# A change to a kernel

A Trainium2 kernel in Tile. Each change is traced through the code before it is run; then its result is given, and at the end why.

## The inputs

From the reference program:

~~~python
D_MODEL = 1024
BATCH = 1
SEQ = 512
DEPTH = 2
N_A = DEPTH // 2
N_B = DEPTH - N_A
EPS = 1e-6
D_FF = ((8 * D_MODEL + 3 * 256 - 1) // (3 * 256)) * 256
SSM_EXPAND = 2
D_INNER = SSM_EXPAND * D_MODEL
SSM_HEADDIM = 64
SSM_HEADS = D_INNER // SSM_HEADDIM
SSM_STATE = 128
SSM_GROUPS = 4
SSM_HPG = SSM_HEADS // SSM_GROUPS
CONV_W = 4
SSD_CHUNK = 256
D_XBC = D_INNER + 2 * SSM_GROUPS * SSM_STATE
D_SSM_IN = D_INNER + D_XBC + SSM_HEADS
NSA_HEADS = 16
NSA_KV_HEADS = 4
NSA_GROUP = NSA_HEADS // NSA_KV_HEADS
NSA_HEAD_DIM = 64
CMP_BLOCK = 32
CMP_STRIDE = 16
CMP_HIDDEN = 256
SEL_BLOCK = 64
N_SEL = 16
WINDOW = 512
Q_BLOCK = 128
N_BRANCH = 3
D_NSA_Q = NSA_HEADS * NSA_HEAD_DIM + NSA_HEADS * N_BRANCH
D_KV = 6 * NSA_KV_HEADS * NSA_HEAD_DIM
ROPE_THETA = 500000.0
ROT_DIMS = NSA_HEAD_DIM // 4
kernel_name = "yoco_mamba2_nsa_hybrid"
~~~

The reference program's inputs, by name, type and shape:

~~~text
x: float32 [1, 512, 1024]
c: float32 [1, 1024]
mod_w: float32 [2, 1024, 6144]
mod_b: float32 [2, 6144]
norm_pre_mix: float32 [2, 1024]
norm_post_mix: float32 [2, 1024]
norm_pre_ffn: float32 [2, 1024]
norm_post_ffn: float32 [2, 1024]
ffn_w_in: float32 [2, 1024, 5632]
ffn_w_out: float32 [2, 2816, 1024]
ssm_w_in: float32 [1, 1024, 5152]
ssm_conv_w: float32 [1, 4, 3072]
ssm_conv_b: float32 [1, 3072]
ssm_dt_bias: float32 [1, 32]
ssm_a_log: float32 [1, 32]
ssm_d: float32 [1, 32]
ssm_norm: float32 [1, 2048]
ssm_w_out: float32 [1, 2048, 1024]
kv_norm: float32 [1024]
kv_mod_w: float32 [1024, 2048]
kv_mod_b: float32 [2048]
w_kv: float32 [1024, 1536]
cmp_pos_k: float32 [32, 64]
cmp_w1_k: float32 [2048, 256]
cmp_w2_k: float32 [256, 64]
cmp_pos_v: float32 [32, 64]
cmp_w1_v: float32 [2048, 256]
cmp_w2_v: float32 [256, 64]
nsa_w_q: float32 [1, 1024, 1072]
nsa_w_o: float32 [1, 1024, 1024]
~~~

## The kernel

This version passes the check below. Parts that the changes do not touch are left out, as marked.

~~~python
from contextlib import ExitStack
import numpy as np
import concourse.bass as bass
import concourse.tile as tile
from concourse import mybir
from concourse._compat import with_exitstack
F32 = mybir.dt.float32
F32R = mybir.dt.float32r
BF16 = mybir.dt.bfloat16
I32 = mybir.dt.int32
AF = mybir.ActivationFunctionType
OP = mybir.AluOpType
AX = mybir.AxisListType
P = 128
S = 512
D = 1024
DFF = 2816
KD = D // P
KF = DFF // P
DI = 2048
KI = DI // P
EPS = 1e-6
NEG = -1.0e30
N_ACC = 2
MODS_SSM = (0, 0, 0, 4, 8)
MODS_FFN = (3, 4)
MODS_BEHIND = (40, 41, 42)
PLAIN = 5
FULL = [slice(0, S)]
HALVES = [slice(0, S // 2), slice(S // 2, S)]
def run(steps):
    for _ in steps:
        pass
class Weights:
    def __init__(self, kern, dram, start=0):
        self.kern, self.dram = kern, dram
        self.unit, self.skip, self.left = start // 8, start % 8, 0
        self.queue = []
    def prefetch(self):
        self.queue.append(self.kern.split_unit(self.dram[self.unit]))
        self.unit += 1
    def next(self, count=1):
        if self.left == 0:
            if not self.queue:
                self.prefetch()
            self.hi, self.lo = self.queue.pop(0)
            self.left, self.skip = 8 - self.skip, 0
        i = 8 - self.left
        self.left -= count
        assert self.left >= 0
        return (self.hi[:, i * P:(i + count) * P], self.lo[:, i * P:(i + count) * P])
    def held(self):
        assert self.left == 0
        hi, lo = self.kern.split_unit(self.dram[self.unit], held=True)
        self.unit += 1
        return [(hi[:, i * P:(i + 1) * P], lo[:, i * P:(i + 1) * P]) for i in range(8)]
class Late:
    def __init__(self, kern):
        self.kern, self.flat, self.made = kern, [], {}
    def add(self, x):
        self.flat.append(x)
    def __len__(self):
        return len(self.flat)
    def __getitem__(self, k):
        if k not in self.made:
            m = self.kern.big(dt=F32R)
            self.kern.split(m[:, 0], m[:, 1], self.flat[k])
            self.made[k] = (m[:, 0], m[:, 1])
        return self.made[k]
class Kernel:
    def __init__(self, ctx, tc, a):
        self.tc, self.nc, self.a = tc, tc.nc, a
        pool = lambda name, bufs=1, **kw: ctx.enter_context(tc.tile_pool(name=name, bufs=bufs, **kw))
        self.const = pool("const")
        self.rawp = pool("rawp", 4)
        self.wp = pool("wp", 6)
        self.t2 = pool("t2", 8)
        self.b4 = pool("b4", 33)
        self.small = pool("small", 2)
        self.psum = pool("psum", 3, space=bass.MemoryType.PSUM)
        self.dram = pool("dram", 1, space=bass.MemoryType.DRAM)
    def acc(self):
        return self.psum.tile([P, 512], F32, name="acc", bufs=N_ACC)
    def seg(self):
        return self.psum.tile([P, 512], F32, name="seg", bufs=6 - N_ACC)
    def banks(self, n, i=0):
        if n == 2:
            return [self.acc(), self.acc()] if i == 0 else [self.seg(), self.seg()]
        return [self.acc() for _ in range(min(n, N_ACC))] + [self.seg() for _ in range(n - N_ACC)]
    def mi(self):
        return self.psum.tile([P, 512], F32, name="mi", bufs=2)
    def tmp(self, shape=(P, 512), dt=F32):
        return self.t2.tile(list(shape), dt, name="t2")
    def big(self, shape=(P, 2, 512), dt=F32):
        return self.b4.tile(list(shape), dt, name="b4")
    def split(self, hi, lo, src, bias=None):
        nc = self.nc
        if bias is None:
            nc.scalar.activation(hi, src, AF.Copy)
            nc.vector.tensor_tensor(out=lo, in0=src, in1=hi.bitcast(F32), op=OP.subtract)
        else:
            nc.scalar.activation(hi, src, AF.Identity, bias=bias)
            nc.vector.scalar_tensor_tensor(out=lo, in0=src, scalar=bias, in1=hi.bitcast(F32),
                                           op0=OP.add, op1=OP.subtract)
    def split_unit(self, dram, held=False):
        nc = self.nc
        raw = self.rawp.tile([P, 1024], F32, name="raw")
        nc.sync.dma_start(raw, dram)
        if held:
            hi, lo = self.big((P, 1024), F32R), self.big((P, 1024), F32R)
        else:
            hi, lo = (self.wp.tile([P, 1024], F32R, name="w") for _ in range(2))
        self.split(hi, lo, raw)
        return hi, lo
    def mm3(self, ps, wh, wl, xh, xl, start, stop, more=False):
        nc = self.nc
        nc.tensor.matmul(ps, wh, xh, start=start, stop=False, skip_group_check=more)
        nc.tensor.matmul(ps, wh, xl, start=False, stop=False, skip_group_check=more)
        nc.tensor.matmul(ps, wl, xh, start=False, stop=stop, skip_group_check=more)
    def linear(self, weights, x, ps=None):
        ps = self.acc() if ps is None else ps
        for k, (xh, xl) in enumerate(x):
            wh, wl = weights.next()
            self.mm3(ps, wh, wl, xh, xl, k == 0, k == len(x) - 1)
        return ps
    def product(self, ps, x, w, start):
        for k in range(4):
            ks = slice(k * P, (k + 1) * P)
            self.mm3(ps, w[:, 0, ks], w[:, 1, ks], x[k][0], x[k][1], start and k == 0, k == 3, more=True)
    def factors(self, h, x, ks):
        nc = self.nc
        part = lambda k0, sl: [(h[k][0][:, sl], h[k][1][:, sl]) for k in range(k0 + ks, k0 + ks + 2)]
        for name, k0, sl in (("a11", 0, HALVES[0]), ("a12", 4, HALVES[0]), ("a22", 4, HALVES[1])):
            x.setdefault(name, []).extend(part(k0, sl))
        u = {}
        for name, k0, sl in (("11", 0, HALVES[0]), ("21", 0, HALVES[1]), ("22", 4, HALVES[1]), ("12", 4, HALVES[0])):
            u[name] = self.tmp((P, 2, 256))
            for k, (hi, lo) in enumerate(part(k0, sl)):
                nc.vector.tensor_tensor(out=u[name][:, k], in0=hi.bitcast(F32), in1=lo.bitcast(F32), op=OP.add)
        s1, s2, s3 = (self.tmp((P, 2, 256)) for _ in range(3))
        nc.vector.tensor_tensor(out=s1, in0=u["21"], in1=u["22"], op=OP.add)
        nc.vector.tensor_tensor(out=s2, in0=s1, in1=u["11"], op=OP.subtract)
        nc.vector.tensor_tensor(out=s3, in0=u["11"], in1=u["21"], op=OP.subtract)
        nc.gpsimd.tensor_tensor(out=u["12"], in0=u["12"], in1=s2, op=OP.subtract)
        def done(name, s):
            t = self.big((P, 2, 2, 256), F32R)
            self.split(t[:, 0], t[:, 1], s)
            x.setdefault(name, []).extend((t[:, 0, k], t[:, 1, k]) for k in range(2))
        done("s2", s2)
        done("s3", s3)
        done("s1", s1)
        yield
        done("s4", u["12"])
    def rights(self, dram, i):
        nc = self.nc
        xr, yr = (self.rawp.tile([P, 1024], F32, name="raw") for _ in range(2))
        nc.sync.dma_start(xr, dram[i])
        nc.sync.dma_start(yr, dram[i + 1])
        b11, b12, b21, b22 = xr[:, 0:512], xr[:, 512:1024], yr[:, 0:512], yr[:, 512:1024]
        t1, t2, t3, t4 = (self.st.tile([P, 512], F32, name="st") for _ in range(4))
        nc.gpsimd.tensor_tensor(out=t1, in0=b12, in1=b11, op=OP.subtract)
        nc.gpsimd.tensor_tensor(out=t2, in0=b22, in1=t1, op=OP.subtract)
        nc.gpsimd.tensor_tensor(out=t3, in0=b22, in1=b12, op=OP.subtract)
        nc.gpsimd.tensor_tensor(out=t4, in0=b21, in1=t2, op=OP.subtract)
        out = {}
        for name, src in (("b11", b11), ("b21", b21), ("t2", t2), ("t3", t3), ("t1", t1), ("b22", b22), ("t4", t4)):
            out[name] = (lambda src=src: self.split_half(src))
        return out
    def seven(self, dram, units, x, done, first):
        nc = self.nc
        late = None
        for i in list(units) + [None]:
            if i is not None:
                w = first if i == units[0] else self.rights(dram, i)
                one, two = self.acc(), self.seg()
                pa, pb = self.tmp(), self.tmp((P, 256))
                b1, b2, b3 = one[:, 0:256], two[:, 0:256], two[:, 256:512]
                self.product(b1, x["a11"], w["b11"](), True)
                nc.scalar.activation(pa[:, 0:256], b1, AF.Copy)
                self.product(b3, x["a12"], w["b21"](), True)
                nc.vector.tensor_tensor(out=pa[:, 0:256], in0=pa[:, 0:256], in1=b3, op=OP.add)
            if late is not None:
                j, lw, l1, l2, la, lb = late
                self.product(l1, x["s4"], lw["b22"](), False)
                self.product(l2, x["a22"], lw["t4"](), False)
                nc.vector.tensor_tensor(out=la[:, 256:512], in0=la[:, 256:512], in1=l2, op=OP.add)
                done(j, la, lb, l1)
                late = None
            if i is not None:
                self.product(b1, x["s2"], w["t2"](), False)
                nc.scalar.activation(pa[:, 256:512], b1, AF.Copy)
                self.product(b2, x["s3"], w["t3"](), True)
                self.product(b1, x["s1"], w["t1"](), False)
                nc.scalar.activation(pb, b1, AF.Copy)
                nc.vector.tensor_tensor(out=pb, in0=pb, in1=b2, op=OP.add)
                late = (i, w, b1, b2, pa, pb)
    def split_half(self, src):
        w = self.wp.tile([P, 2, 512], F32R, name="w")
        self.split(w[:, 0], w[:, 1], src)
        return w
    def linear_start(self, weights, x, count, parts):
        pss = self.banks(count)
        ws = [weights.held() for _ in range(count)]
        for sl in parts:
            for ps, w in zip(pss, ws):
                for k, (xh, xl) in enumerate(x):
                    self.mm3(ps[:, sl], w[k][0], w[k][1], xh[:, sl], xl[:, sl], k == 0, k == len(x) - 1)
        return pss
    def mod(self, n, behind=False):
        nc = self.nc
        raw = self.rawp.tile([P, 1024], F32, name="raw")
        nc.sync.dma_start(raw, self.a["mod"][n])
        i = nc.vector.scalar_tensor_tensor(out=raw, in0=raw, scalar=1.0, in1=self.cs, op0=OP.mult, op1=OP.mult,
                                           accum_out=self.modc[:, n:n + 1])
        if behind:
            self.tc.keep_in_program_order(i)
        nc.vector.tensor_tensor(out=self.modc[:, n:n + 1], in0=self.modc[:, n:n + 1],
                                in1=self.col("mod_b", n), op=OP.add)
    def mod_cols(self, first):
        return self.modc[:, first:first + KD]
    def col(self, name, i=0, n=1):
        o = VEC[name][0] + i
        return self.vec[:, o:o + n]
    def scale_cols(self, gain, mod0, plus):
        o = self.const.tile([P, KD], F32, name=f"sc_{gain[0]}_{gain[1]}")
        self.nc.vector.scalar_tensor_tensor(out=o, in0=self.mod_cols(mod0), scalar=float(plus),
                                            in1=self.col(gain[0], gain[1], KD), op0=OP.add, op1=OP.mult)
        return o
    def rsqrt(self, sums, n):
        nc = self.nc
        w = sums.shape[-1]
        v = self.small.tile([P, 4], F32, name="v")[:, 0:w]
        nc.vector.tensor_scalar(v, sums, -0.5 / n, -0.5 * EPS, op0=OP.mult, op1=OP.add)
        y0 = self.small.tile([P, 4], I32, name="y0")[:, 0:w]
        nc.vector.tensor_scalar(y0, v.bitcast(I32), -0.5, 519526879.0, op0=OP.mult, op1=OP.add)
        y = y0.bitcast(F32)
        t = self.small.tile([P, 4], F32, name="t")[:, 0:w]
        for i in range(3):
# ... lines 239 to 244 left out
            y2 = self.small.tile([P, 4], F32, name="y2")[:, 0:w]
# ... lines 246 to 248 left out
    def rstd(self, sums, n):
        nc = self.nc
        ps = self.mi()
        for t in range(4):
            nc.tensor.matmul(ps[:, t:t + 1], sums[:, t * P:(t + 1) * P], self.ones[:, 0:1], start=True, stop=True)
        y = self.rsqrt(ps[:, 0:4], n)
        ps = self.mi()
        for t in range(4):
            nc.tensor.transpose(ps[:, t * P:(t + 1) * P], y[:, t:t + 1].to_broadcast([P, P]), self.ident)
        return ps
    def unit_rows(self, x, out):
        nc = self.nc
        n = len(x)
        s = self.small.tile([P, 4], F32, name="sx", bufs=4)[:, 0:n]
# ... lines 263 to 274 left out
    def turned(self, xn, k, count=1):
        ps = self.mi()
        n = len(xn)
        for j in range(count):
            for t in range(n):
                at = (j * n + t) * P
                self.nc.tensor.transpose(ps[:, at:at + P], xn[t][:, (k + j) * P:(k + j + 1) * P], self.ident)
        return [ps[:, j * n * P:(j + 1) * n * P] for j in range(count)]
    def modulate(self, h, src, scale, shift, k, sl):
        nc = self.nc
        u = self.tmp((P, sl.stop - sl.start))
        if k % 2:
            nc.vector.tensor_scalar(u, src, scale[:, k:k + 1], shift[:, k:k + 1], op0=OP.mult, op1=OP.add)
        else:
            nc.scalar.activation(u, src, AF.Identity, scale=scale[:, k:k + 1], bias=shift[:, k:k + 1])
        self.split(h[k][0][:, sl], h[k][1][:, sl], u)
    def rows(self, cols):
        nc = self.nc
        o = self.big((P, D))
        for i in range(2):
            ps = self.mi()
            for j in range(4):
                nc.tensor.transpose(ps[:, j * P:(j + 1) * P], cols[:, 4 * i + j:4 * i + j + 1].to_broadcast([P, P]),
                                    self.ident)
            nc.scalar.activation(o[:, i * 512:(i + 1) * 512], ps, AF.Copy)
        return o
    def pairs(self, n):
        out = []
        for _ in range(n):
            t = self.big(dt=F32R)
            out.append((t[:, 0], t[:, 1]))
        return out
    def mm3_rows(self, ps, x, t, wh, wl, start, stop):
        nc = self.nc
        ts = slice(t * P, (t + 1) * P)
        nc.tensor.matmul(ps, x[0][:, ts], wh, start=start, stop=False)
        nc.tensor.matmul(ps, x[0][:, ts], wl, start=False, stop=False)
        nc.tensor.matmul(ps, x[1][:, ts], wh, start=False, stop=stop)
    def project_out(self, dram, x, x_src, gain, x_dst, first=None, after=None, mods=(), held=()):
        nc = self.nc
        nk = len(x)
        row = self.rows(gain)
        sq = self.small.tile([P, 2, 4], F32, name="sq")
        yg = [None] * 4
        def evacuate(ps, t, c):
            junk = self.tmp()
            nc.scalar.activation(junk, ps, AF.Square, accum_out=sq[:, c, t:t + 1])
            if yg[t] is None:
                yg[t] = self.big((P, D))
            cs = slice(512 * c, 512 * c + 512)
            nc.vector.tensor_tensor(out=yg[t][:, cs], in0=ps, in1=row[:, cs], op=OP.mult)
        cols = [0, 1]
        if first is not None:
            cols = [1]
            weights = Weights(self, dram)
            pss = first
            for k in range(nk):
                wh, wl = weights.next(4)
                for t in range(4):
                    self.mm3_rows(pss[t], x[k], t, wh, wl, k == 0, k == nk - 1)
                if k < len(mods):
                    self.mod(mods[k])
            for t in range(4):
                evacuate(pss[t], t, 0)
        xin = self.load_x(x_src)
        held = list(held)
        for i in range(2):
            if first is not None:
                weights = Weights(self, dram, 4 * nk)
            elif i == 0:
                held += [self.split_unit(dram[k], held=True) for k in range(len(held), nk)]
            ts = [2 * i, 2 * i + 1]
            pss = self.banks(2, i) if first is not None else self.banks(4, i)
            apart = nk if held else 6
            kept = []
            for k in range(nk):
                for ci, c in enumerate(cols):
                    if held:
                        wh, wl = (w[:, 512 * c:512 * c + 512] for w in held[k])
                    else:
                        wh, wl = weights.next(4)
                    if k >= nk - apart:
                        kept.append((k, ci, wh, wl))
                        continue
                    for t in ts:
                        self.mm3_rows(pss[2 * ci + t - ts[0]], x[k], t, wh, wl, k == 0, k == nk - 1)
            for t in ts:
                for k, ci, wh, wl in kept:
                    self.mm3_rows(pss[2 * ci + t - ts[0]], x[k], t, wh, wl, k == 0, k == nk - 1)
                for ci, c in enumerate(cols):
                    evacuate(pss[2 * ci + t - ts[0]], t, c)
            for part in ([t] for t in ts) if after is None else [ts]:
                lo, hi = part[0], part[-1] + 1
                s = self.small.tile([P, 2], F32, name="s")[:, 0:hi - lo]
                nc.vector.tensor_tensor(out=s, in0=sq[:, 0, lo:hi], in1=sq[:, 1, lo:hi], op=OP.add)
                rs = self.rsqrt(s, D)
                for t in part:
                    for cs in [slice(0, D)] if after is not None else [slice(0, 512), slice(512, D)]:
                        nc.vector.scalar_tensor_tensor(out=xin[t][:, cs], in0=yg[t][:, cs], scalar=rs[:, t - lo:t - lo + 1],
                                                       in1=xin[t][:, cs], op0=OP.mult, op1=OP.add)
                        nc.sync.dma_start(x_dst[t][:, cs], xin[t][:, cs])
            if after is not None:
                xn = [yg[t] for t in ts]
                self.unit_rows([xin[t] for t in ts], xn)
                after(xn, HALVES[i])
    def constants(self, places, name):
        t = self.big((P, sum(n for _, n in places.values())))
        self.nc.sync.dma_start(t, self.a[name])
        return lambda key: t[:, places[key][0]:places[key][0] + places[key][1]]
    def load_x(self, src):
        out = []
        for t in range(4):
            out.append(self.big((P, D)))
            self.nc.sync.dma_start(out[t], src[t])
        return out
    def x_scratch(self, name):
        return self.dram.tile([4, P, D], F32, name=name)
    def run(self, out):
        nc = self.nc
        a = self.a
        self.vec = self.const.tile([P, NVEC], F32, name="vec")
        self.modc = self.const.tile([P, 112], F32, name="modc")
        self.ident = self.const.tile([P, P], F32, name="ident")
        self.identb = self.const.tile([P, P], BF16, name="identb")
        self.ones = self.const.tile([P, P], F32, name="ones")
        crow = self.rawp.tile([P, D], F32, name="raw")[0:1]
        self.cs = self.big((P, D))
        nc.sync.dma_start(crow, a["c"])
        x = self.load_x(a["x"])
        nc.scalar.dma_start(self.ident, a["ident"])
        nc.scalar.dma_start(self.vec, a["vec"])
        nc.gpsimd.memset(self.ones, 1.0)
        nc.vector.tensor_copy(out=self.identb, in_=self.ident)
        for i in range(2):
            ps = self.mi()
            nc.tensor.matmul(ps, self.ones[0:1, :], crow[:, i * 512:(i + 1) * 512], start=True, stop=True)
            nc.scalar.activation(self.cs[:, i * 512:(i + 1) * 512], ps, AF.Silu)
        xa, xb, xc = (self.x_scratch(n) for n in ("xa", "xb", "xc"))
        h = self.mamba(x, a["x"], xa)
        h = self.ffn(0, h, xa, xb)
        h = self.nsa(h, xb, xc)
        self.ffn(1, h, xc, out)
    def before(self, gain, mod0, keep=None):
        h, scales = [], []
        def after(xn, sl):
            if not h:
                h.extend(self.pairs(KD))
                scales.append(self.scale_cols(gain, mod0 + 8, 1.0))
            scale = scales[0]
            for k in range(0, KD, 2):
                src = self.turned(xn, k, 2)
                for j in range(2):
                    self.modulate(h, src[j], scale, self.mod_cols(mod0), k + j, sl)
                    if keep is not None:
                        self.nc.scalar.activation(keep[k + j][:, sl], src[j], AF.Copy)
        return h, after
    def ffn(self, i, h, x_src, x_dst):
        nc = self.nc
        win = Weights(self, self.a[f"ffn_in{i}"])
        mods = [] if i else list(range(40, 112))
        start, each = MODS_FFN
        mid = []
        pss = self.linear_start(win, h, 6, HALVES)
        if i:
            return self.ffn_seven(win, h, pss, x_src, x_dst)
        for f in range(KF):
            pa, pb = pss[2 * f:2 * f + 2] if f < 3 else (self.linear(win, h), self.linear(win, h))
            s = self.tmp()
            nc.scalar.activation(s, pa, AF.Silu)
            nc.vector.tensor_tensor(out=s, in0=s, in1=pb, op=OP.mult)
            m = self.big(dt=F32R)
            self.split(m[:, 0], m[:, 1], s)
            mid.append((m[:, 0], m[:, 1]))
            if f >= start:
                for j in mods[(f - start) * each:(f - start + 1) * each]:
                    self.mod(j, j in MODS_BEHIND)
        gain = self.scale_cols(("post_ffn", 8 * i), 48 * i + 40, 0.0)
        first = [self.seg() for _ in range(4)]
        keep = [self.big() for _ in range(KD // 2)]
        keep = [keep[k // 2][:, k % 2] for k in range(KD)]
        h, after = self.before(("kv_norm", 0), 96, keep)
        self.project_out(self.a["ffn_out0"], mid, x_src, gain, x_dst, first, after)
        return h, keep
    def ffn_seven(self, win, h, pss, x_src, x_dst):
        nc = self.nc
        mid = Late(self)
        flat = []
        def tile(f):
            if f % 2 == 0:
                flat.append(self.big())
            return flat[f // 2][:, f % 2]
        def start(f, pa, pb):
            s = self.tmp()
            nc.scalar.activation(s, pa, AF.Silu)
            m = tile(f)
            nc.vector.tensor_tensor(out=m, in0=s, in1=pb, op=OP.mult)
            mid.add(m)
        es = ExitStack()
        self.st = es.enter_context(self.tc.tile_pool(name="seven", bufs=5))
        x, dram, units = {}, self.a["ffn_in1"], range(2 * PLAIN, 2 * KF, 2)
        engines = mybir.EngineType
        with self.tc.manual_schedule(engines={engines.Activation, engines.DVE, engines.Pool}):
            a = self.factors(h, x, 0)
            next(a)
            win.prefetch()
            start(0, *pss[0:2])
            win.prefetch()
            b = self.factors(h, x, 2)
            next(b)
            start(1, *pss[2:4])
            win.prefetch()
            start(2, *pss[4:6])
            run(a)
            win.prefetch()
            run(b)
            pss = [self.linear(win, h) for _ in range(2)]
            first = self.rights(dram, units[0])
            start(3, *pss)
            pss = [self.linear(win, h) for _ in range(2)]
            for name in ("b11", "b21"):
                w = first[name]()
                first[name] = lambda w=w: w
            start(4, *pss)
        def done(i, a, b, b1):
            nc.scalar.activation(a, a, AF.Silu)
            m = tile(i // 2)
            nc.vector.tensor_tensor(out=m[:, 0:256], in0=a[:, 0:256], in1=b1, op=OP.mult)
            nc.vector.tensor_tensor(out=m[:, 256:512], in0=a[:, 256:512], in1=b, op=OP.mult)
            mid.add(m)
        with es:
            self.seven(dram, units, x, done, first)
        gain = self.scale_cols(("post_ffn", 8), 48 + 40, 0.0)
        return self.project_out(self.a["ffn_out1"], mid, x_src, gain, x_dst, [self.seg() for _ in range(4)])
    def conv(self, ps, j):
        nc = self.nc
        t = self.tmp()
        nc.scalar.activation(t, ps, AF.Identity, scale=self.col("conv_w", 3 * 24 + j), bias=self.col("conv_b", j))
        for i in (1, 2, 3):
            nc.vector.scalar_tensor_tensor(out=t[:, i:S], in0=ps[:, 0:S - i], scalar=self.col("conv_w", (3 - i) * 24 + j),
                                           in1=t[:, i:S], op0=OP.mult, op1=OP.add)
        return t
    def steps(self, ps, c):
        nc = self.nc
        t = self.tmp((32, 512))
        nc.scalar.activation(t, ps[0:32, :], AF.Identity, bias=self.col("dt_bias")[0:32])
        yield
# ... lines 521 to 537 left out
        dt = self.keep.tile([P, 4, 32], F32, name="dt")
        nc.vector.scalar_tensor_tensor(out=dt.rearrange("p b h -> p (b h)"), in0=p, scalar=2.0, in1=m,
                                       op0=OP.mult, op1=OP.add)
        al = self.keep.tile([P, 32], F32, name="al")
        src = self.a["a_log"]
        nc.sync.dma_start(al, bass.AP(tensor=src.tensor, offset=src.offset, ap=[[0, P], [1, 32]]))
        nc.scalar.activation(al, al, AF.Exp)
        da = self.tmp((P, 4, 32))
        for b in range(4):
            nc.vector.scalar_tensor_tensor(out=da[:, b], in0=dt[:, b], scalar=-1.0, in1=al, op0=OP.mult, op1=OP.mult)
        ps = self.mi()
        tri = c("tri")
# ... lines 550 to 559 left out
        self.nacs = self.keep.tile([P, 4, 32], F32, name="nacs")
        nc.vector.tensor_scalar(self.nacs, acs, -1.0, None, op0=OP.mult)
        self.tdt = self.keep.tile([P, 2, 32], F32, name="tdt")
# ... lines 563 to 569 left out
        at = self.tmp((32, 512))
        nc.scalar.activation(at, pt[0:32, :], AF.Copy)
        self.acsd = self.dram.tile([32, S], F32, name="acsd")
        nc.sync.dma_start(self.acsd, at)
        self.dt = dt
    def mamba(self, x, x_src, x_dst):
        nc = self.nc
        with ExitStack() as es:
            self.keep = es.enter_context(self.tc.tile_pool(name="ssm", bufs=1))
# ... lines 579 to 583 left out
            scale = self.const.tile([P, KD], F32, name="sc_first")
# ... lines 585 to 595 left out
            def split_group(g):
                for u in yn[g]:
                    m = self.big(dt=F32R)
                    self.split(m[:, 0], m[:, 1], u)
                    xo.append((m[:, 0], m[:, 1]))
# ... lines 601 to 640 left out
    def gate(self, w, h, out, ps=None):
        ps = self.linear(w, h, ps)
        self.nc.scalar.activation(out, ps, AF.Silu)
        return out
    def exponents(self, hd, c):
        nc = self.nc
        e = self.big((P, 768))
        nc.sync.dma_start(e[:, 0:512], self.acsd[hd:hd + 1, :].to_broadcast([P, 512]))
        v = e[:, 0:512].rearrange("p (k b l) -> p k b l", k=2, b=2)
        mask = c("mask_t")[:, None, :].to_broadcast([P, 2, P])
        nc.gpsimd.tensor_tensor(out=e[:, 512:768].rearrange("p (k l) -> p k l", k=2), in0=v[:, :, 1], in1=mask,
                                op=OP.add)
        nc.gpsimd.tensor_tensor(out=v[:, :, 0], in0=v[:, :, 0], in1=mask, op=OP.add)
        return e
    def ssd(self, g, bt, ct, xs, w, h, c, zs):
# ... lines 656 to 693 left out
        st = self.tmp()
        nc.scalar.activation(st, ps, AF.Copy)
        ssq = self.small.tile([P, 512], F32, name="ssq")
# ... lines 697 to 738 left out
    def rope(self, ps, factor, flat, out):
        nc = self.nc
        nc.scalar.activation(flat, ps, AF.Copy, scale=factor)
        yield
        sw = self.tmp()
        nc.vector.stream_shuffle(out=sw, in_=flat, mask=ROT_SWAP)
        nc.gpsimd.tensor_tensor(out=sw, in0=sw, in1=self.sin, op=OP.mult)
        r = self.tmp()
        nc.vector.tensor_tensor(out=r, in0=flat, in1=self.cos, op=OP.mult)
        yield
        nc.vector.tensor_tensor(out=r, in0=r, in1=sw, op=OP.add)
        hl = self.big(dt=F32R)
        nc.scalar.activation(hl[:, 0], r, AF.Copy)
        yield
        nc.vector.tensor_tensor(out=hl[:, 1], in0=r, in1=hl[:, 0].bitcast(F32), op=OP.subtract)
        out(hl)
    def compress_in(self, ps, t, t2):
        nc = self.nc
        d = self.tmp((P, 2, 256))
        nc.scalar.activation(d, ps.rearrange("p (i two) -> p two i", two=2), AF.Copy)
        for i in range(2):
            for par in range(2):
                nc.sync.dma_start(t2[64 * par:64 * par + 64, 2 * t + i], d[64 * i:64 * i + 64, par])
    def compress_blocks(self, t2, which):
        nc = self.nc
        pe = self.col("pe_" + which, 0, 16)
        win = t2.rearrange("p h (c r) -> p r h c", r=8)
        out = []
        for g in range(2):
            hi = self.big((P, 8, 4, 32), F32R)
            lo = self.big((P, 8, 4, 32), F32R)
            nc.gpsimd.memset(hi[:, :, 1:4, 31:32].bitcast(F32), 0.0)
            nc.gpsimd.memset(lo[:, :, 1:4, 31:32].bitcast(F32), 0.0)
            self.split(hi[:, :, :, 0:31], lo[:, :, :, 0:31], win[:, :, :, g:g + 31])
            self.split(hi[:, :, 0, 31], lo[:, :, 0, 31], pe[:, 8 * g:8 * g + 8])
            out += [(hi[:, r].rearrange("p h c -> p (h c)"), lo[:, r].rearrange("p h c -> p (h c)")) for r in range(8)]
        return out
    def compress(self, blocks, which, c):
# ... lines 777 to 779 left out
        for r, (hi, lo) in enumerate(blocks):
            wh, wl = weights.next(2)
            self.mm3(ps[:, 0:256], hi, lo, wh, wl, r == 0, r == 15)
        hid = self.tmp((P, 256))
        nc.vector.tensor_copy(out=hid, in_=ps[:, 0:256])
        ps = self.mi()
        for b in range(2):
            nc.tensor.matmul(ps[:, b * P:(b + 1) * P], hid[:, b * P:(b + 1) * P], c("add_pe"), start=True, stop=True)
        ht = self.tmp((P, 2, P))
        nc.scalar.activation(ht.rearrange("p a b -> p (a b)"), ps[:, 0:256], AF.Silu)
        return ht
    def nsa(self, came, x_src, x_dst):
        nc = self.nc
        hk, xt = came
        with ExitStack() as es:
            keep = self.keep = es.enter_context(self.tc.tile_pool(name="att", bufs=1))
            c = self.constants(CST_A, "cst_a")
            self.mask_q = keep.tile([P, P], BF16, name="mask_q")
            nc.vector.tensor_copy(out=self.mask_q, in_=c("mask_q"))
            rot = self.big()
            self.cos, self.sin = rot[:, 0], rot[:, 1]
            nc.sync.dma_start(self.cos, self.a["cos"])
            nc.sync.dma_start(self.sin, self.a["sin"])
            w2 = keep.tile([P, 2, 192], F32, name="w2")
            nc.sync.dma_start(w2, self.a["cmp2"])
            kc = keep.tile([P, 4, 64], F32, name="kc")
            nc.gpsimd.memset(kc, 0.0)
            w = Weights(self, self.a["kv"])
            pss = self.linear_start(w, hk, 6, HALVES)
            tile = lambda: pss.pop(0) if pss else self.linear(w, hk)
            t2 = {}
            for which in "kv":
                t2[which] = self.big((P, 4, 256))
                for t in range(2):
                    self.compress_in(tile(), t, t2[which])
            ks = [[self.big(dt=F32R) for _ in range(2)] for _ in range(4)]
            for br in range(2):
                for t in range(2):
                    def spread(hl, br=br, t=t):
                        for i in range(2):
                            for part in range(2):
                                for half in range(2):
                                    nc.sync.dma_start(ks[2 * t + i][part][64 * half:64 * half + 64, br].bitcast(F32),
                                                      hl[64 * i:64 * i + 64, part].bitcast(F32))
                    run(self.rope(tile(), 1.0, self.tmp(), spread))
            blocks = {which: self.compress_blocks(t2[which], which) for which in "kv"}
            pv = self.banks(4)
            for k in range(KD):
                wh, wl = w.next(4)
                for b in range(4):
                    bs = slice(b * P, (b + 1) * P)
                    self.mm3(pv[b], hk[k][0][:, bs], hk[k][1][:, bs], wh, wl, k == 0, k == KD - 1)
            vt = []
            for b in range(4):
                if b % 2 == 0:
                    v2 = self.big()
                nc.scalar.activation(v2[:, b % 2], pv[b], AF.Copy)
                vt.append(v2[:, b % 2])
            scale = self.scale_cols(("pre_mix", 8), 48 + 8, 1.0)
            h = self.pairs(KD)
            for k in range(KD):
                self.modulate(h, xt[k], scale, self.mod_cols(48), k, FULL[0])
            w = Weights(self, self.a["q"])
            ps = self.linear(w, h)
            gt = self.tmp((64, 512))
            nc.scalar.activation(gt, ps[0:64], AF.Copy)
            ps = self.mi()
            for b in range(4):
                nc.tensor.transpose(ps[:, b * 64:(b + 1) * 64], gt[:, b * P:(b + 1) * P], self.ident[0:64, 0:64])
            gates = keep.tile([P, 4, 64], F32, name="gates")
# ... lines 850 to 854 left out
            def queries(t):
                if t % 2 == 0:
                    flats[t // 2] = self.big()
                ps = self.acc()
                for k, (xh, xl) in enumerate(h):
                    wh, wl = w.next()
                    self.mm3(ps, wh, wl, xh, xl, k == 0, k == KD - 1)
                    yield
                yield from self.rope(ps, 0.125, flats[t // 2][:, t % 2], lambda hl: qs.update({t: hl}))
# ... lines 864 to 875 left out
            vc = self.big((P, 4, 2, P))
            nc.gpsimd.memset(vc, 0.0)
            rep = self.big((P, 2, 4, 4, 32))
            for b in range(2):
# ... lines 880 to 894 left out
            def av(t, b):
                if b == order[0]:
                    pos[t] = self.acc()
                self.weigh(pos[t], p.pop((t, b)), vt, t, b, b == order[0])
                if b == order[-1]:
                    nc.tensor.matmul(pos[t], vc[:, t // 2, t % 2], pcs[t // 2], start=False, stop=True,
                                     skip_group_check=True)
                    m = self.big(dt=F32R)
                    self.split(m[:, 0], m[:, 1], pos.pop(t))
                    o.append((m[:, 0], m[:, 1]))
# ... lines 905 to 944 left out
    def compressed(self, flat, kc, gates, kv, c, o):
        nc = self.nc
        add = c("cmp_add").rearrange("p (b c) -> p b c", c=32)
# ... lines 948 to 958 left out
        m = self.small.tile([P, 16], F32, name="cm")
# ... lines 960 to 965 left out
        d = self.small.tile([P, 4, 4], F32, name="cd")
# ... lines 967 to 977 left out
    def scores(self, q, ks, t, b):
# ... lines 979 to 982 left out
        nm = self.small.tile([P, 4], F32, name="nm", bufs=4)
        d = self.small.tile([P, 4], F32, name="d", bufs=4)
# ... lines 985 to 1012 left out
        return {"p": p, "d": d}
    def normalise(self, unit, gates, t, b):
        nc = self.nc
        d = unit["d"]
        nc.vector.reciprocal(d, d)
        g = gates[:, b, 6 * t:6 * t + 6].rearrange("p (i r) -> p i r", r=3)[:, :, 1:3]
        nc.vector.tensor_tensor(out=d.rearrange("p (i r) -> p i r", r=2), in0=d.rearrange("p (i r) -> p i r", r=2),
                                in1=g, op=OP.mult)
        for i, p in enumerate(unit["p"]):
            nc.vector.tensor_scalar(p, p, d[:, i:i + 1], None, op0=OP.mult)
    def turn_over(self, unit, b, part):
        nc = self.nc
        n = (b + 1) * P
# ... lines 1026 to 1047 left out
        return out
    def weigh(self, po, unit, vt, t, b, first):
        bs = slice(b * P, (b + 1) * P)
        kv = t // 2
        for r in range(2):
            for a in range(b + 1):
                for i in range(2):
                    self.nc.tensor.matmul(po[64 * i:64 * i + 64, bs],
                                          vt[a][:, r * 256 + kv * 64:r * 256 + kv * 64 + 64],
                                          unit["w"][2 * i + r][:, a * P:(a + 1) * P],
                                          start=first and r == 0 and a == 0, stop=True,
                                          skip_group_check=True)
@with_exitstack
def trunk(ctx, tc, a, out):
    Kernel(ctx, tc, a).run(out)
ROT_SWAP = list(range(8, 16)) + list(range(0, 8)) + list(range(16, 32))
def _places(items):
    at, o = {}, 0
    for name, n in items:
        at[name] = (o, n)
        o += n
    return at, o
VEC, NVEC = _places([("mod_b", 112), ("pre_mix", 16), ("post_mix", 16), ("pre_ffn", 16), ("post_ffn", 16),
                     ("kv_norm", 8), ("conv_w", 96), ("conv_b", 24), ("ssm_norm", 16), ("ssm_d", 16),
                     ("dt_bias", 1), ("pe_k", 16), ("pe_v", 16)])
CST_M, _ = _places([("tri", 128), ("mask_t", 128)])
CST_A, _ = _places([("mask_q", 128), ("add_pe", 128), ("cmp_add", 128), ("cmp_ok", 128)])
# ... lines 1075 to 1089 left out
    return np.eye(P, dtype=np.float32), m, q, np.concatenate([cos, cos]), np.concatenate([sin, sin])
def _cols(v):
    return np.ascontiguousarray(v).reshape(-1, P).T
def _blocks(w, order):
    k, n = w.shape
    b = w.reshape(k // P, P, n // P, P).transpose(0, 2, 1, 3)
    i = np.array(order)
    b = b[i[:, 0], i[:, 1]]
    return np.ascontiguousarray(b.reshape(-1, 8, P, P).transpose(0, 2, 1, 3)).reshape(-1, P, 8 * P)
def _plain(w, tiles=None):
    k, n = w.shape[0] // P, w.shape[1] // P
    return _blocks(w, [(i, j) for j in (range(n) if tiles is None else tiles) for i in range(k)])
def _halves(w):
    return _blocks(w, [(k, n) for c in range(2) for k in range(w.shape[0] // P) for n in range(4 * c, 4 * c + 4)])
def _rows(w, width):
    k, n = w.shape
    per = 1024 // n
    return np.ascontiguousarray(w.reshape(k // P // per, per, P, n).transpose(0, 2, 1, 3)).reshape(-1, P, 1024)
def prepare(i):
    g = {k: np.asarray(v) for k, v in i.items()}
    r = {"c": g["c"], "a_log": g["ssm_a_log"].reshape(1, 32)}
    r["x"] = g["x"][0].reshape(4, P, D)
    r["mod"] = np.concatenate([g["mod_w"][0].T, g["mod_w"][1].T, g["kv_mod_w"].T]).reshape(112, P, D)
    vec = [_cols(g["mod_b"].reshape(-1)), _cols(g["kv_mod_b"])]
    for n in ("norm_pre_mix", "norm_post_mix", "norm_pre_ffn", "norm_post_ffn", "kv_norm"):
        vec.append(_cols(g[n].reshape(-1)))
    vec += [_cols(g["ssm_conv_w"][0].reshape(-1)), _cols(g["ssm_conv_b"][0]), _cols(g["ssm_norm"][0])]
    vec += [_cols(np.repeat(g["ssm_d"][0], 64)), np.tile(g["ssm_dt_bias"][0], 4)[:, None]]
    for n in "kv":
        vec.append(g["cmp_pos_" + n].reshape(16, P).T)
    r["vec"] = np.ascontiguousarray(np.concatenate(vec, 1))
    r["ident"], r["cst_m"], r["cst_a"], r["cos"], r["sin"] = _constants()
    w = g["ssm_w_in"][0]
    z, xbc, dt = w[:, :DI], w[:, DI:DI + 3072], w[:, DI + 3072:]
    w = np.concatenate([np.tile(dt, (1, 4)), z, xbc], 1)
    tiles = [0]
    for q in range(4):
        tiles += [17 + 16 + q, 17 + 20 + q] + [17 + 4 * q + j for j in range(4)] + [1 + 4 * q + j for j in range(4)]
    r["ssm_in"] = _blocks(w, [(k, n) for k in range(KD) for n in tiles[:6]]
                          + [(k, n) for n in tiles[6:] for k in range(KD)])
    r["ssm_out"] = _halves(g["ssm_w_out"][0])
    for j in range(2):
        n = PLAIN if j else KF
        order = [(k, t) for f in range(n) for t in (f, KF + f) for k in range(KD)]
        order += [(k, t) for f in range(n, KF) for h in range(2) for t in (f, KF + f) for k in range(4 * h, 4 * h + 4)]
        r[f"ffn_in{j}"] = _blocks(g["ffn_w_in"][j], order)
        r[f"ffn_out{j}"] = _halves(g["ffn_w_out"][j])
    w = g["w_kv"]
    k = _plain(w, [0, 1, 2, 3, 4, 5, 8, 9])
    v = _rows(np.concatenate([w[:, 768:1024], w[:, 1280:1536]], 1), 512)
    r["kv"] = np.concatenate([k, v])
    w = g["nsa_w_q"][0]
    gate = w[:, D:]
    r["q"] = _plain(np.concatenate([gate, gate, gate[:, :32], w[:, :D]], 1))
    r["o"] = _blocks(g["nsa_w_o"][0], [(k, n) for k in range(KD) for n in range(KD)])
    for n in "kv":
        r["cmp1_" + n] = _rows(g["cmp_w1_" + n], 256)
# ... lines 1147 to 1149 left out
def kernel(**inputs):
    import concourse.bacc as bacc
    from concourse.bass_utils import run_bass_kernel_spmd
    arrays = {f"in_{k}_dram": v for k, v in prepare(inputs).items()}
    nc = bacc.Bacc("TRN2", target_bir_lowering=False, num_devices=1)
    a = {k[3:-5]: nc.dram_tensor(k, v.shape, F32, kind="ExternalInput").ap() for k, v in arrays.items()}
    out = nc.dram_tensor("out_0_dram", (4, P, D), F32, kind="ExternalOutput").ap()
    with tile.TileContext(nc) as tc:
        trunk(tc, a, out)
    r = run_bass_kernel_spmd(nc, [arrays], core_ids=[0])
    return np.asarray(r.results[0]["out_0_dram"]).reshape(1, S, D)
~~~

## The check

Each version is built for the chip and then run in the instruction-level simulator with its race detector on. The run must end, and the outputs must be finite and agree with the reference within bounds. A version can fail by a data race, a semaphore race, a deadlock, NaN or inf, wrong values, a read of memory that it has not written, or a refusal by the build. The simulator fills memory that was never written with NaN and refuses most reads of bytes that still belong to an earlier tile. Tile gives a tile its slot at its first write; tiles of one tag take their slots in the order in which the code first writes them, while other ready work may be reordered; a deadlock over slots is found when the kernel is built.

## Change 1, to the kernel above

~~~diff
--- before.py
+++ after.py
@@ -23,8 +23,9 @@
 NEG = -1.0e30
 N_ACC = 2
 MODS_SSM = (0, 0, 0, 4, 8)
-MODS_FFN = (3, 4)
-MODS_BEHIND = (40, 41, 42)
+MODS_IN = (*range(40, 48), *range(96, 112), 48)
+MODS_OUT = tuple(range(49, 82))
+MODS_KV = tuple(range(82, 96))
 PLAIN = 5
 FULL = [slice(0, S)]
 HALVES = [slice(0, S // 2), slice(S // 2, S)]
@@ -138,10 +139,10 @@
             for k, (hi, lo) in enumerate(part(k0, sl)):
                 nc.vector.tensor_tensor(out=u[name][:, k], in0=hi.bitcast(F32), in1=lo.bitcast(F32), op=OP.add)
         s1, s2, s3 = (self.tmp((P, 2, 256)) for _ in range(3))
-        nc.vector.tensor_tensor(out=s1, in0=u["21"], in1=u["22"], op=OP.add)
-        nc.vector.tensor_tensor(out=s2, in0=s1, in1=u["11"], op=OP.subtract)
+        nc.vector.tensor_tensor(out=s1, in0=u["22"], in1=u["21"], op=OP.subtract)
+        nc.vector.scalar_tensor_tensor(out=s2, in0=s1, scalar=-1.0, in1=u["11"], op0=OP.mult, op1=OP.subtract)
         nc.vector.tensor_tensor(out=s3, in0=u["11"], in1=u["21"], op=OP.subtract)
-        nc.gpsimd.tensor_tensor(out=u["12"], in0=u["12"], in1=s2, op=OP.subtract)
+        nc.vector.scalar_tensor_tensor(out=u["12"], in0=u["12"], scalar=-1.0, in1=s2, op0=OP.mult, op1=OP.subtract)
         def done(name, s):
             t = self.big((P, 2, 2, 256), F32R)
             self.split(t[:, 0], t[:, 1], s)
@@ -154,14 +155,15 @@
     def rights(self, dram, i):
         nc = self.nc
         xr, yr = (self.rawp.tile([P, 1024], F32, name="raw") for _ in range(2))
+        t2, t3, t4 = (self.st.tile([P, 512], F32, name="st") for _ in range(3))
         nc.sync.dma_start(xr, dram[i])
         nc.sync.dma_start(yr, dram[i + 1])
-        b11, b12, b21, b22 = xr[:, 0:512], xr[:, 512:1024], yr[:, 0:512], yr[:, 512:1024]
-        t1, t2, t3, t4 = (self.st.tile([P, 512], F32, name="st") for _ in range(4))
-        nc.gpsimd.tensor_tensor(out=t1, in0=b12, in1=b11, op=OP.subtract)
-        nc.gpsimd.tensor_tensor(out=t2, in0=b22, in1=t1, op=OP.subtract)
-        nc.gpsimd.tensor_tensor(out=t3, in0=b22, in1=b12, op=OP.subtract)
-        nc.gpsimd.tensor_tensor(out=t4, in0=b21, in1=t2, op=OP.subtract)
+        nc.sync.dma_start(t3, dram[i][:, 512:1024])
+        nc.gpsimd.dma_start(xr[:, 512:1024], dram[i][:, 0:512], accum_op=OP.add)
+        nc.gpsimd.dma_start(t3, dram[i + 1][:, 512:1024], accum_op=OP.add)
+        b11, t1, b21, b22 = xr[:, 0:512], xr[:, 512:1024], yr[:, 0:512], yr[:, 512:1024]
+        nc.gpsimd.tensor_tensor(out=t2, in0=b22, in1=t1, op=OP.add)
+        nc.gpsimd.tensor_tensor(out=t4, in0=b21, in1=t2, op=OP.add)
         out = {}
         for name, src in (("b11", b11), ("b21", b21), ("t2", t2), ("t3", t3), ("t1", t1), ("b22", b22), ("t4", t4)):
             out[name] = (lambda src=src: self.split_half(src))
@@ -206,14 +208,12 @@
                 for k, (xh, xl) in enumerate(x):
                     self.mm3(ps[:, sl], w[k][0], w[k][1], xh[:, sl], xl[:, sl], k == 0, k == len(x) - 1)
         return pss
-    def mod(self, n, behind=False):
+    def mod(self, n):
         nc = self.nc
         raw = self.rawp.tile([P, 1024], F32, name="raw")
         nc.sync.dma_start(raw, self.a["mod"][n])
-        i = nc.vector.scalar_tensor_tensor(out=raw, in0=raw, scalar=1.0, in1=self.cs, op0=OP.mult, op1=OP.mult,
-                                           accum_out=self.modc[:, n:n + 1])
-        if behind:
-            self.tc.keep_in_program_order(i)
+        nc.vector.scalar_tensor_tensor(out=raw, in0=raw, scalar=1.0, in1=self.cs, op0=OP.mult, op1=OP.mult,
+                                       accum_out=self.modc[:, n:n + 1])
         nc.vector.tensor_tensor(out=self.modc[:, n:n + 1], in0=self.modc[:, n:n + 1],
                                 in1=self.col("mod_b", n), op=OP.add)
     def mod_cols(self, first):
@@ -334,6 +334,7 @@
                     self.mm3_rows(pss[t], x[k], t, wh, wl, k == 0, k == nk - 1)
                 if k < len(mods):
                     self.mod(mods[k])
+            mods = mods[nk:]
             for t in range(4):
                 evacuate(pss[t], t, 0)
         xin = self.load_x(x_src)
@@ -358,6 +359,9 @@
                         continue
                     for t in ts:
                         self.mm3_rows(pss[2 * ci + t - ts[0]], x[k], t, wh, wl, k == 0, k == nk - 1)
+                if mods and i and k % 2 == 0:
+                    self.mod(mods[0])
+                    mods = mods[1:]
             for t in ts:
                 for k, ci, wh, wl in kept:
                     self.mm3_rows(pss[2 * ci + t - ts[0]], x[k], t, wh, wl, k == 0, k == nk - 1)
@@ -431,32 +435,7 @@
     def ffn(self, i, h, x_src, x_dst):
         nc = self.nc
         win = Weights(self, self.a[f"ffn_in{i}"])
-        mods = [] if i else list(range(40, 112))
-        start, each = MODS_FFN
-        mid = []
         pss = self.linear_start(win, h, 6, HALVES)
-        if i:
-            return self.ffn_seven(win, h, pss, x_src, x_dst)
-        for f in range(KF):
-            pa, pb = pss[2 * f:2 * f + 2] if f < 3 else (self.linear(win, h), self.linear(win, h))
-            s = self.tmp()
-            nc.scalar.activation(s, pa, AF.Silu)
-            nc.vector.tensor_tensor(out=s, in0=s, in1=pb, op=OP.mult)
-            m = self.big(dt=F32R)
-            self.split(m[:, 0], m[:, 1], s)
-            mid.append((m[:, 0], m[:, 1]))
-            if f >= start:
-                for j in mods[(f - start) * each:(f - start + 1) * each]:
-                    self.mod(j, j in MODS_BEHIND)
-        gain = self.scale_cols(("post_ffn", 8 * i), 48 * i + 40, 0.0)
-        first = [self.seg() for _ in range(4)]
-        keep = [self.big() for _ in range(KD // 2)]
-        keep = [keep[k // 2][:, k % 2] for k in range(KD)]
-        h, after = self.before(("kv_norm", 0), 96, keep)
-        self.project_out(self.a["ffn_out0"], mid, x_src, gain, x_dst, first, after)
-        return h, keep
-    def ffn_seven(self, win, h, pss, x_src, x_dst):
-        nc = self.nc
         mid = Late(self)
         flat = []
         def tile(f):
@@ -471,7 +450,8 @@
             mid.add(m)
         es = ExitStack()
         self.st = es.enter_context(self.tc.tile_pool(name="seven", bufs=5))
-        x, dram, units = {}, self.a["ffn_in1"], range(2 * PLAIN, 2 * KF, 2)
+        x, dram, units = {}, self.a[f"ffn_in{i}"], range(2 * PLAIN, 2 * KF, 2)
+        mods = [] if i else list(MODS_IN)
         engines = mybir.EngineType
         with self.tc.manual_schedule(engines={engines.Activation, engines.DVE, engines.Pool}):
             a = self.factors(h, x, 0)
@@ -495,16 +475,27 @@
                 w = first[name]()
                 first[name] = lambda w=w: w
             start(4, *pss)
-        def done(i, a, b, b1):
+        def done(unit, a, b, b1):
             nc.scalar.activation(a, a, AF.Silu)
-            m = tile(i // 2)
-            nc.vector.tensor_tensor(out=m[:, 0:256], in0=a[:, 0:256], in1=b1, op=OP.mult)
-            nc.vector.tensor_tensor(out=m[:, 256:512], in0=a[:, 256:512], in1=b, op=OP.mult)
+            m = tile(unit // 2)
+            for part, v in ((m[:, 0:256], b1), (m[:, 256:512], b)):
+                at = a[:, 0:256] if v is b1 else a[:, 256:512]
+                nc.vector.scalar_tensor_tensor(out=part, in0=at, scalar=-1.0, in1=v, op0=OP.mult, op1=OP.mult)
             mid.add(m)
+            for _ in range(1 + unit // 2 % 2):
+                if mods:
+                    self.mod(mods.pop(0))
         with es:
             self.seven(dram, units, x, done, first)
-        gain = self.scale_cols(("post_ffn", 8), 48 + 40, 0.0)
-        return self.project_out(self.a["ffn_out1"], mid, x_src, gain, x_dst, [self.seg() for _ in range(4)])
+        gain = self.scale_cols(("post_ffn", 8 * i), 48 * i + 40, 0.0)
+        first = [self.seg() for _ in range(4)]
+        if i:
+            return self.project_out(self.a["ffn_out1"], mid, x_src, gain, x_dst, first)
+        keep = [self.big() for _ in range(KD // 2)]
+        keep = [keep[k // 2][:, k % 2] for k in range(KD)]
+        h, after = self.before(("kv_norm", 0), 96, keep)
+        self.project_out(self.a["ffn_out0"], mid, x_src, gain, x_dst, first, after, MODS_OUT)
+        return h, keep
     def conv(self, ps, j):
         nc = self.nc
         t = self.tmp()
@@ -804,6 +795,7 @@
             nc.sync.dma_start(w2, self.a["cmp2"])
             kc = keep.tile([P, 4, 64], F32, name="kc")
             nc.gpsimd.memset(kc, 0.0)
+            mods = list(MODS_KV)
             w = Weights(self, self.a["kv"])
             pss = self.linear_start(w, hk, 6, HALVES)
             tile = lambda: pss.pop(0) if pss else self.linear(w, hk)
@@ -822,6 +814,7 @@
                                     nc.sync.dma_start(ks[2 * t + i][part][64 * half:64 * half + 64, br].bitcast(F32),
                                                       hl[64 * i:64 * i + 64, part].bitcast(F32))
                     run(self.rope(tile(), 1.0, self.tmp(), spread))
+                    self.mod(mods.pop(0))
             blocks = {which: self.compress_blocks(t2[which], which) for which in "kv"}
             pv = self.banks(4)
             for k in range(KD):
@@ -829,6 +822,8 @@
                 for b in range(4):
                     bs = slice(b * P, (b + 1) * P)
                     self.mm3(pv[b], hk[k][0][:, bs], hk[k][1][:, bs], wh, wl, k == 0, k == KD - 1)
+                if mods:
+                    self.mod(mods.pop(0))
             vt = []
             for b in range(4):
                 if b % 2 == 0:
@@ -1129,7 +1124,7 @@
                           + [(k, n) for n in tiles[6:] for k in range(KD)])
     r["ssm_out"] = _halves(g["ssm_w_out"][0])
     for j in range(2):
-        n = PLAIN if j else KF
+        n = PLAIN
         order = [(k, t) for f in range(n) for t in (f, KF + f) for k in range(KD)]
         order += [(k, t) for f in range(n, KF) for h in range(2) for t in (f, KF + f) for k in range(4 * h, 4 * h + 4)]
         r[f"ffn_in{j}"] = _blocks(g["ffn_w_in"][j], order)
~~~

### Trace

1. Hunks in diff order.
 - Constants: `MODS_IN`, `MODS_OUT` and `MODS_KV` replace the old list of columns 40 to 111.
 - `factors`: signs of s1, s2 and s4; s4 moves from Pool to VectorE.
 - `rights`: three `st` tiles, one more load, and two accumulating DMAs into `xr[:, 512:1024]` and `t3`.
 - `mod`: the `behind` argument goes.
 - `project_out`: `mods = mods[nk:]`, and a `mod` on even k of the second pass (tag `raw`, `modc`).
 - `ffn`: both layers take the seven-product path; `done` negates and issues mods.
 - `nsa`: mods in the rope loop and the pv loop.
 - `prepare`: `n = PLAIN` for both layers.

2. Are the new signs still a correct seven-product scheme? New s1 = a22-a21, s2 = a21-a22-a11, s3 = a11-a21, s4 = -a12-s2. New t1 = b11+b12, t3 = b12+b22, t2 = b22+t1, t4 = b21+t2. Take the old scheme with a12, a22, b12 and b21 negated. Its s1 and t1 are both the negatives of the new ones, so their product is unchanged. Its a22 and t4 are both negated, so that product is unchanged too. s2, s3, s4, t2, t3 and b22 agree directly, and a12·b21 keeps its sign. The scheme then gives C11 and C21 true, and C12 and C22 negated. `done` multiplies `b1` (C12) and `b` (C22) with `scalar=-1.0`, and `v is b1` picks the matching half of `a`. The algebra closes.

3. Are the accumulating DMAs legal and ordered? They are issued with `nc.gpsimd.dma_start(..., accum_op=OP.add)`, F32 to F32. The Trainium skill's DMA page allows accumulation only from GpSimd, and warns that any other access of the same bytes must be awaited through its semaphore. The earlier writers are `nc.sync.dma_start(xr, dram[i])` and `nc.sync.dma_start(t3, ...)`. Each pair writes the same bytes of one tile, a write-after-write that Tile tracks with a semaphore. The readers of t1 and t3 come after them. The original b12 is not named again, so overwriting it is harmless.

4. Can `st` or `raw` block? First writes per call run t3, t2, t4, with five buffers. The first unit holds three; the second takes two more, and its t4 waits for t2 or t3 of the first, both split during the first trip. Only t4 of the first unit lives into the late part. `raw` has four: after `rights` of the second unit all are taken. `done` comes after the split of `lw["b22"]` and the Pool read of b21, so the first unit's pair can free for one or two mods. Every dependence points backwards, and no cycle shows.

5. Does the layer-0 weight layout agree? `linear_start` consumes six units (f = 0 to 2), and four prefetches cover f = 3 and 4, so ten units are used. `units` begins at 2·5 = 10 and ends before 44. `prepare` now orders layer 0 with `n = PLAIN`, which matches.

6. Does `MODS_IN` finish before its readers? It has 8 + 16 + 1 = 25 entries. `done` runs for f = 5 to 21: nine odd trips with two slots and eight even with one, 26 in all. The first trip f = 5 pops 40 and 41, a middle trip such as f = 13 pops two, and the list is empty after f = 21. The `post_ffn` gain reads 40 to 47 and `before` reads 96 to 111; both are written first.

7. Does `MODS_OUT` finish? It is 49 to 81, 33 entries. The first loop has nk = 22 trips and issues 49 to 70. `mods[nk:]` leaves 11. The second pass with i = 1 issues at k = 0, 2, ..., 20, eleven times: 71 to 81. The `continue` for kept products belongs to the inner `ci` loop, so it does not skip the mod. This count is exact.

8. Does `MODS_KV` finish? `tuple(range(82, 96))` has 14 entries. The rope site, `self.mod(mods.pop(0))`, sits inside `for br in range(2)` and `for t in range(2)`: four calls, columns 82 to 85. The pv site, `if mods: self.mod(mods.pop(0))`, sits in `for k in range(KD)` outside the `b` loop. With KD = 8 it issues 86 at k = 0, 90 at k = 4 and 93 at k = 7. Together that is twelve. Entries 94 and 95 remain in the list, and `mods` is a local name that this diff introduces in `nsa`, with no other added use.

9. Who else writes columns 94 and 95 of `modc`? The tile is created in `run` as `self.const.tile([P, 112], ...)` with no memset there. `mod(n)` writes only column n. The removed layer-0 loop had (22-3)·4 = 76 places for 72 columns and wrote them all; that block is gone. `MODS_IN` and `MODS_OUT` hold neither number. The left-out mamba lines are not changed, and the passing code left 40 to 111 to the removed loop. So nothing shown writes these two columns.

10. Are they read? In layer 1, `ffn` does `gain = self.scale_cols(("post_ffn", 8 * i), 48 * i + 40, 0.0)`: with i = 1 that is `mod_cols(88)`, i.e. `self.modc[:, 88:96]`. VectorE reads all eight columns in one instruction. Columns 94 and 95 were never written, on any schedule. The NaN there would go through `rows(gain)`, where a transpose spreads it over output columns 768 to 1023, and into `yg` and the output.

11. Could a slot deadlock stop the build earlier? `cs` now lives in `b4` into `nsa`. In layer 0's `project_out`: 22 mids + row 1 + `cs` 1 + `yg` 4 + `xin` 4 = 32 of 33. The new `h` and `keep` tiles wait until the second pass frees mids, and that pass needs no new `b4` tile. In `nsa`, once the held weights are free: constants 1, rot 1, hk 8, xt 4, cs 1, ks 8, one remaining t2 and eight block tiles make 32 at the peak, with short-lived `hl` tiles released by their DMAs. `v2` comes after pv, when hk frees. It is tight, but no cycle shows.

12. Weighing: algebra, DMA order, weight layout and the first two mod lists hold. The slot count is the lesser doubt. The certain fault is the count in `nsa`: 4 + 8 calls for 14 columns, so the layer-1 `post_ffn` gain reads two never-written columns of `modc`. The forecast is a read of unwritten memory, with NaN as its visible form.

Verdict before the run: it reads memory that it has not written, or goes out of bounds (chance of passing: 3 in 100).

### Result

The version read memory that it had not written, or went out of bounds.

~~~text
RuntimeError: Attempt to read data for sbuf tensor modc_79 (id: 7) accessed memory that's partially uninitialized
~~~

## Trying a fix

Steps 8 to 10 found it: `modc_79` is the `modc` tile, and its uninitialized part is columns 94 and 95, left by twelve calls for the fourteen entries of `MODS_KV`. Both must be written before layer 1; draining the list after the pv loop does that and moves no other column.

~~~diff
--- before.py
+++ after.py
@@ -825,4 +825,6 @@
                 if mods:
                     self.mod(mods.pop(0))
+            while mods:
+                self.mod(mods.pop(0))
             vt = []
             for b in range(4):
~~~

Four calls in the rope loop, eight in the pv loop and two in the drain cover 82 to 95, so `mod_cols(88)` is fully written. The drain takes two more `raw` tiles and keeps `cs` slightly longer; neither waits on a later tile, so a new deadlock is unlikely. What remains is a fault the first one hid: wrong values from the seven-product path now in both layers, or a race around the accumulating DMAs. A pass is the likelier outcome. Chance of passing: 77 in 100.

The patched version passed the check.

The pass confirms that columns 94 and 95 were all that stopped the run, and that the added `raw` tiles and longer-held `cs` block no slot; the patched version was not run on a chip. The patch cures the fault and gives up no part of the change. One "must" is too strong: "Both must be written before layer 1". The limit is the read of columns 88 to 95 for the layer-1 `post_ffn` gain; the drain stands in `nsa`, before that read.

## Why change 1 failed

The deciding rule comes from the check: a VectorE read of SBUF bytes never written, such as the gain's read of `modc` here, is refused. Before the change, the removed loop over `list(range(40, 112))` protected the gain, since its 76 places covered all 72 columns. On a chip the result would suffer too (inferred, not run): those gains would come from bytes that the kernel never wrote, so output columns 768 to 1023 could not be trusted.

The trace in hindsight. The forecast before the run was right in kind. Step 8 decided it with 4 + 8 = 12 calls for 14 entries; steps 9 and 10 carried the two columns to the gain. One clause of step 12 does not match the run: it gave NaN as the fault's visible form, but the run stopped with a refused read, so step 10's NaN in the output was not reached. The recounts of steps 6 and 7 hold: 25 entries against 26 places, and 22 + 11 = 33.

The trace named no second fault, and the patched version showed none. The failing run got past the build, which settles step 11's deadlock doubt for that version, and the pass settles it for the patched one. The patched version keeps the signs, accumulating DMAs and weight order of steps 2, 3 and 5, so those hold under the check.

To carry over. When a change splits one list of column writes among several loops, count each loop's calls against its list, and check that every column a later slice reads has been written; `if mods:` stops an extra pop but hides entries left over.
